# A change to a kernel

A Trainium2 kernel in Tile. Each change is traced through the code before it is run; then its result is given, and at the end why.

## The inputs

From the reference program:

~~~python
D_MODEL = 1024
BATCH = 1
SEQ = 1024
DEPTH = 1
N_BRANCH = 4
MIX_WIDTH = D_MODEL // 4
S5_GROUP_CH = 16
S5_GROUPS = MIX_WIDTH // S5_GROUP_CH
S5_STATE = 64
SGU_CHUNK = 128
SGU_GROUPS = MIX_WIDTH // 64
DN_HEAD_DIM = 64
DN_HEADS = MIX_WIDTH // DN_HEAD_DIM
DN_CONV = 4
DN_CHUNK = 64
DIFF_V_DIM = 64
DIFF_HEADS = MIX_WIDTH // DIFF_V_DIM
DIFF_QK_DIM = DIFF_V_DIM // 2
ATTN_BLOCK = 128
D_FF = 2816
FFN_CONV = 3
EPS = 1e-6
IN_SIZES = (
    MIX_WIDTH,
    2 * MIX_WIDTH,
    3 * MIX_WIDTH,
    MIX_WIDTH,
    DN_HEADS,
    DN_HEADS,
    MIX_WIDTH,
    MIX_WIDTH,
    MIX_WIDTH,
    N_BRANCH * D_MODEL,
)
N_IN = sum(IN_SIZES)
IN_SPLITS = tuple(int(s) for s in np.cumsum(IN_SIZES)[:-1])
kernel_name = 'hybrid_parallel_gated_block'
_first_inputs = setup_inputs
_narrow_inputs = setup_inputs
~~~

The reference program's inputs, by name, type and shape:

~~~text
x: float32 [1, 1024, 1024]
norm_mix_g: float32 [1, 1024]
w_in: float32 [1, 1024, 6664]
s5_lam_re: float32 [1, 16, 64]
s5_lam_im: float32 [1, 16, 64]
s5_log_step: float32 [1, 16]
s5_b_re: float32 [1, 16, 64, 16]
s5_b_im: float32 [1, 16, 64, 16]
s5_c_re: float32 [1, 16, 16, 64]
s5_c_im: float32 [1, 16, 16, 64]
s5_d: float32 [1, 256]
s5_w_glu: float32 [1, 256, 256]
s5_b_glu: float32 [1, 256]
sgu_norm_g: float32 [1, 256]
sgu_w_s: float32 [1, 4, 128, 128]
sgu_b_s: float32 [1, 4, 128]
dn_conv_w: float32 [1, 4, 768]
dn_a_log: float32 [1, 4]
dn_dt_bias: float32 [1, 4]
dn_norm_g: float32 [1, 64]
diff_lq1: float32 [1, 32]
diff_lk1: float32 [1, 32]
diff_lq2: float32 [1, 32]
diff_lk2: float32 [1, 32]
diff_norm_g: float32 [1, 64]
w_br_s5: float32 [1, 256, 1024]
w_br_sgu: float32 [1, 256, 1024]
w_br_dn: float32 [1, 256, 1024]
w_br_diff: float32 [1, 256, 1024]
w_out: float32 [1, 1024, 1024]
norm_ffn_g: float32 [1, 1024]
ffn_w_up: float32 [1, 1024, 5632]
ffn_conv_w: float32 [1, 3, 5632]
ffn_conv_b: float32 [1, 5632]
ffn_w_down: float32 [1, 2816, 1024]
norm_final_g: float32 [1024]
~~~

## The kernel

This version passes the check below. Parts that the changes do not touch are left out, as marked.

~~~python
import itertools
import math
from contextlib import ExitStack
import numpy as np
import concourse.bass as bass
import concourse.tile as tile
from concourse import mybir
from concourse._compat import with_exitstack
F32 = mybir.dt.float32
F32R = mybir.dt.float32r
BF16 = mybir.dt.bfloat16
I32 = mybir.dt.int32
AF = mybir.ActivationFunctionType
ALU = mybir.AluOpType
AX = mybir.AxisListType
PSUM = bass.MemoryType.PSUM
DRAM = bass.MemoryType.DRAM
P = 128
L = 1024
NK = 8
EPS = 1e-6
NEG = -1.0e30
GELU_C = math.sqrt(2.0 / math.pi)
LAM_INIT = 0.8 - 0.6 * math.exp(-0.3 * 0)
N_FF = 22
S5_G = 16
S5_NG = 2
SLOPES = [2.0 ** (-8.0 * (h + 1) / 4) for h in range(4)]
# ... lines 29 to 35 left out
    same = row // 64 == col // 64
# ... lines 37 to 51 left out
def alibi_rows():
    t = np.arange(L)
    k = np.zeros((9, L), np.float32)
    k[0] = t % 128
    q = np.zeros((4, 9, L), np.float32)
    for j in range(8):
        k[1 + j] = t // 128 == j
        for h in range(4):
            q[h, 1 + j] = -SLOPES[h] * 128.0 * (t // 128 - j)
    for h in range(4):
        q[h, 0] = SLOPES[h]
    return k, q
class Builder:
    def __init__(self, ctx, tc, a, out):
        self.ctx, self.tc, self.nc, self.a, self.out = ctx, tc, tc.nc, a, out
        self.n = 0
        self.owed = 0.0
        self.lo_pool = False
        self.queue = iter(())
    def pool(self, stack, name, bufs=1, space=None, side=None):
        kw = {} if space is None else {"space": space}
        if side is not None:
            kw["side"] = side
        return stack.enter_context(self.tc.tile_pool(name=name, bufs=bufs, **kw))
    def mark(self, name):
        self.fill(FILL.get(name, 0.0))
    def fill(self, us):
        self.owed += us
        while self.owed > 0.0:
            with self.tc.high_priority(offset=-BEHIND):
                got = next(self.queue, None)
            if got is None:
                self.owed = 0.0
                break
            self.owed -= got
    def t(self, pool, shape, dt=F32, tag=None, bufs=None):
        self.n += 1
        kw = {} if bufs is None else {"bufs": bufs}
        return pool.tile(list(shape), dt, tag=tag, name=f"{tag}_{self.n}", **kw)
    def psums(self, stack, name, **bufs):
        self.pp = self.pool(stack, name, space=PSUM)
        self.pb = bufs
    def ps(self, tag="ps"):
        if tag not in self.pb:
            tag = "ps"
        return self.t(self.pp, [P, L if tag == "p2" else 512], F32, tag, self.pb[tag])
    def copy_to(self, eng, out, in_):
        if eng is self.nc.scalar:
            eng.copy(out, in_)
        else:
            eng.tensor_copy(out, in_)
    def split(self, hi, lo, src, e_hi=None, e_lo=None):
        self.copy_to(e_hi or self.nc.scalar, hi, src)
        (e_lo or self.nc.vector).tensor_tensor(lo, src, hi.bitcast(F32), op=ALU.subtract)
    def load_block(self, src, e_hi=None, e_lo=None, n=8, tag="w", step=8, bufs=(2, 2)):
        raw = self.t(self.wp, [P, 8, 128], F32, tag + "raw", bufs[0])
        self.nc.sync.dma_start(raw[:, :n, :], src)
        out = []
        for k0 in range(0, n, step):
            m = min(step, n - k0)
            hi = self.t(self.wp, [P, step, 128], F32R, tag + "hi", bufs[1])
            lo = self.t(self.wp, [P, step, 128], F32R, tag + "lo", bufs[1])
            self.split(hi[:, :m, :], lo[:, :m, :], raw[:, k0:k0 + m, :], e_hi, e_lo)
            out += [(hi[:, k, :], lo[:, k, :]) for k in range(m)]
        return out
    def mm3(self, out, pairs):
        n, last = 0, 3 * len(pairs) - 1
        for wh, wl, xh, xl in pairs:
            for w, x in ((wh, xh), (wl, xh), (wh, xl)):
                self.nc.tensor.matmul(out, w, x, start=n == 0, stop=n == last)
                n += 1
    def dense(self, w, x, evac, ps=None, width=L):
        for a in range(0, width, 512):
            s = slice(a, a + 512)
            o = ps() if ps else self.ps("pd")
            self.mm3(o, [(wh, wl, x[0][:, k, s], x[1][:, k, s]) for k, (wh, wl) in enumerate(w)])
            evac(s, o)
    def project(self, blk, evac, gate=False):
        e_lo = self.nc.gpsimd
        if gate:
            w = self.load_block(self.a["w_in"][blk], e_lo=e_lo, tag="g", step=4, bufs=(1, 2))
            ps = lambda: self.t(self.pg, [P, 512], F32, "pg", 2)
        else:
            w = self.load_block(self.a["w_in"][blk], e_lo=e_lo if self.lo_pool else None, step=4, bufs=(1, 3))
            ps = None
        self.dense(w, (self.h_hi, self.h_lo), evac, ps)
    def scaled(self, out, ps, s, sc=None):
        r = self.rt[:ps.shape[0], s]
        if sc is None:
            self.nc.vector.tensor_tensor(out, ps, r, op=ALU.mult)
        else:
            self.nc.vector.scalar_tensor_tensor(out, ps, sc, r, op0=ALU.mult, op1=ALU.mult)
    def rsqrt(self, pool, v, shape, tag):
        nc = self.nc
        y = self.t(pool, shape, F32, tag + "y")
        a = self.t(pool, shape, F32, tag + "a")
        nc.vector.tensor_scalar(a.bitcast(I32), v.bitcast(I32), 1, None, op0=ALU.logical_shift_right)
        nc.vector.tensor_scalar(y.bitcast(I32), a.bitcast(I32), -1.0, float(0x5F3759DF), op0=ALU.mult, op1=ALU.add)
        for _ in range(3):
            nc.vector.tensor_tensor(a, y, y, op=ALU.mult)
            nc.vector.scalar_tensor_tensor(a, a, -0.5, v, op0=ALU.mult, op1=ALU.mult)
            nc.vector.scalar_tensor_tensor(y, a, 1.5, y, op0=ALU.add, op1=ALU.mult)
        return y
# ... lines 155 to 169 left out
    def sincos_small(self, pool, th, shape, tag):
# ... lines 171 to 201 left out
        return t1, t2
    def norm_split(self, pool, x, g, hi, lo, ssq, first, e_add):
        nc = self.nc
        nc.scalar.activation(hi, x, AF.Copy, scale=g)
        nc.vector.scalar_tensor_tensor(lo, x, g, hi.bitcast(F32), op0=ALU.mult, op1=ALU.subtract)
        if first:
            nc.scalar.activation(ssq, x, AF.Square)
        else:
            sq = self.t(pool, ssq.shape, F32, "rms_sq", 2)
            nc.scalar.activation(sq, x, AF.Square)
            e_add.tensor_tensor(ssq, ssq, sq, op=ALU.add)
    def rms_scale(self, out, ssq, pool):
        n = out.shape[1]
        ps = self.ps()
        self.nc.tensor.matmul(ps[:, :n], self.mean_w, ssq, start=True, stop=True)
        self.rsqrt_act(out, ps[:, :n], 1.0, pool)
    def rsqrt_act(self, out, ps, sc, pool, tag="rms_t", bufs=1):
        nc = self.nc
        am = self.t(pool, [P, 2, out.shape[1]], F32, tag, bufs)
        a, m = am[:, 0], am[:, 1]
        nc.vector.tensor_scalar(m, ps, sc, EPS, op0=ALU.mult, op1=ALU.add)
        nc.scalar.activation(a, m, AF.Ln)
        nc.scalar.activation(out, a, AF.Exp, scale=-0.5)
        nc.vector.tensor_tensor(a, out, out, op=ALU.mult)
        nc.vector.scalar_tensor_tensor(a, a, -0.5, m, op0=ALU.mult, op1=ALU.mult)
        nc.vector.scalar_tensor_tensor(out, a, 1.5, out, op0=ALU.add, op1=ALU.mult)
    def setup(self):
        nc, tc, ctx = self.nc, self.tc, self.ctx
        self.cp = self.pool(ctx, "const", side="left")
        self.dp = self.pool(ctx, "dram", space=DRAM)
        self.c = self.t(self.cp, [P, C_END], F32, "consts")
        self.ident = self.c[:, C_ID:C_ID + 128]
        self.mean_w = self.t(self.cp, [P, 128], F32, "meanw")
        nc.vector.memset(self.mean_w, 1.0 / 1024)
        self.eps_col = self.t(self.cp, [P, 1], F32, "epscol")
        nc.vector.memset(self.eps_col, EPS)
        self.cols = self.t(self.cp, [P, self.a["cols"].shape[1]], F32, "cols")
        self.rt = self.t(self.cp, [P, L], F32, "rt")
    def col(self, name, n=None):
        o, w = COLS[name]
        return self.cols[:, o:o + w]
    def norm_in(self):
        nc = self.nc
        with ExitStack() as st:
            xp = self.pool(st, "xin", side="right")
            ssq, xs = [], []
# ... lines 248 to 262 left out
    def dn_scalars(self, keep, pool):
# ... lines 264 to 289 left out
        S = [P, 8, 4]
# ... lines 291 to 319 left out
        pg = self.ps()
        nc.tensor.matmul(pg[:, 0:32], self.d[:, D_TRI64:D_TRI64 + 128], gf, start=True, stop=True)
        nc.tensor.matmul(pg[:, 32:64], self.c[:, C_BLK64:C_BLK64 + 128], gf, start=True, stop=True)
        G = self.t(cp, [P, 2, 8, 4], F32, "G")
        nc.vector.tensor_copy(G.rearrange("p a m h -> p (a m h)"), pg[:, 0:64])
# ... lines 325 to 330 left out
    def conv(self, c, t, s, halo, w, b=None):
        nc = self.nc
        n = halo.shape[1]
        if b is None:
            nc.scalar.activation(c[:, s], t, AF.Copy, scale=w[:, n:n + 1])
        else:
            nc.scalar.activation(c[:, s], t, AF.Identity, scale=w[:, n:n + 1], bias=b)
        for d in range(1, n + 1):
# ... lines 339 to 351 left out
        def evac(s, ps):
            t = self.t(pool, [P, 512], F32, "silt", 1)
            self.scaled(t, ps, s)
            self.conv(c, t, s, halo, cw)
            nc.scalar.activation(t, c[:, s], AF.Tanh, scale=0.5)
            nc.vector.scalar_tensor_tensor(c[:, s], t, 1.0, c[:, s], op0=ALU.add, op1=ALU.mult)
        self.project(B_DN + blk, evac)
        return c
    def dn_convs(self, pool, pr):
        return [self.dn_conv(pool, b, tag) for b, tag in ((pr, "sq"), (2 + pr, "sk"), (4 + pr, "sv"))]
    def to_tokens(self, src, f):
        pt = self.ps()
        for i in range(4):
            m = 4 * f + i
            self.nc.tensor.transpose(pt[:, 128 * i:128 * i + 128], src[:, 128 * m:128 * m + 128], self.ident)
        return pt
    def dn_pair(self, pool, pr, src):
# ... lines 369 to 372 left out
        S = [P, 8, 2]
# ... lines 374 to 416 left out
        for i in range(6):
            dst = (pt if i < 4 else pt2)[0:32, 128 * (i % 4):128 * (i % 4) + 128]
            nc.tensor.transpose(dst, qd[:, i].rearrange("p a m h -> p (a m h)"), self.ident)
        delta = self.d[0:32, D_DELTA:D_DELTA + 8]
        def row(i):
            src = (pt if i < 4 else pt2)[0:32, 128 * (i % 4):128 * (i % 4) + 128]
            r = self.t(pool, [32, 8, 128], F32R, "row", 2)
            v.tensor_tensor(r, src.unsqueeze(1).to_broadcast([32, 8, 128]), delta.unsqueeze(2).to_broadcast([32, 8, 128]), op=ALU.mult)
            return r.rearrange("p m t -> p (m t)")
        def spread(sel, r, f):
            ps = self.ps()
            nc.tensor.matmul(ps, self.sel[0:32, 128 * sel:128 * sel + 128], r[:, 512 * f:512 * f + 512], start=True, stop=True)
            return ps
        wq = self.t(pool, [P, 8, 256], F32, "WQ")
# ... lines 431 to 436 left out
        pgl = self.ps()
        nc.tensor.matmul(pgl[:, 0:16], self.sel[0:32, 0:128], r.rearrange("p m c -> p (m c)"), start=True, stop=True)
        v.tensor_copy(gl, pgl[:, 0:16])
        for i, src in ((3, sk), (0, sq), (1, sq), (2, sk)):
# ... lines 441 to 448 left out
        E = self.t(pool, [P, 2, 8, 128], F32, "E")
        LT = self.t(pool, [P, 2, 8, 128], F32, "LT")
# ... lines 451 to 461 left out
        for hh in range(2):
            hp = slice(64 * hh, 64 * hh + 64)
            for m2 in range(4):
                ps = self.ps()
                for i in range(2):
                    m = 2 * m2 + i
                    nc.tensor.matmul(ps[:, 256 * i:256 * i + 256], sk[hp, 128 * m:128 * m + 128],
                                     kq[hp, m].rearrange("p a t -> p (a t)"), start=True, stop=True)
                p4 = ps.rearrange("p (m a t) -> p m a t", m=2, a=2)
                ms = slice(2 * m2, 2 * m2 + 2)
                v.tensor_tensor(LT[:, hh, ms, :], p4[:, :, 0, :], E[:, hh, ms, :], op=ALU.mult)
                v.tensor_tensor(E[:, hh, ms, :], p4[:, :, 1, :], E[:, hh, ms, :], op=ALU.mult)
        AT = E
        ahead = None if pr else self.dn_convs(pool, 1)
        self.mark("inv1")
        ld = self.t(self.dp, [4, 32, 16, 32], F32, "dnL", 2)
        xd = self.t(self.dp, [4, 16, 32, 32], F32, "dnX", 2)
        Ls = self.t(pool, [64, 32, 32], F32, "row", 2)
        X = self.t(pool, [64, 32, 32], F32, "row", 2)
# ... lines 481 to 506 left out
        for hh in range(2):
            for f in range(2):
                ms = range(4 * f, 4 * f + 4)
                sl = slice(4 * f, 4 * f + 4)
                p1 = self.ps()
                for i, m in enumerate(ms):
                    nc.tensor.matmul(p1[:, 128 * i:128 * i + 128], Di[:, 8 * hh + m, :], rk_tile[:, m, :, hh, :], start=True, stop=True)
                yw = self.t(pool, [P, 2, 512], F32, "row", 2)
                y, w = yw[:, 0], yw[:, 1]
                nc.scalar.copy(y, p1)
                p2 = self.ps()
                for i, m in enumerate(ms):
                    nc.tensor.matmul(p2[:, 128 * i:128 * i + 128], LT16[:, 8 * hh + m, :], y[:, 128 * i:128 * i + 128], start=True, stop=True)
                nc.scalar.copy(w, p2)
                p3 = self.ps()
                for i, m in enumerate(ms):
                    nc.tensor.matmul(p3[:, 128 * i:128 * i + 128], Di[:, 8 * hh + m, :], w[:, 128 * i:128 * i + 128], start=True, stop=True)
                v.tensor_tensor(rk_tile[:, sl, :, hh, :], y.rearrange("p (m a d) -> p m a d", m=4, a=2),
                                p3.rearrange("p (m a d) -> p m a d", m=4, a=2), op=ALU.subtract)
# ... lines 526 to 538 left out
        for ch in range(16):
# ... lines 540 to 543 left out
            p1 = self.ps()
            nc.tensor.matmul(p1[:, 0:128], wq[:, m, 128 * hf:128 * hf + 128], St, start=True, stop=True)
            v.tensor_tensor(u, u, p1[rows, 0:128], op=ALU.subtract)
            nc.scalar.copy(o[rows, m, :], p1[other, 0:128])
            p2 = self.ps()
            nc.tensor.matmul(p2[:, 0:128], kdec[rows, m].rearrange("p h d -> p (h d)"), u, start=True, stop=True)
            for hh in range(2):
                hp = slice(64 * hh, 64 * hh + 64)
                v.scalar_tensor_tensor(St[hp, hp], St[hp, hp], gl[hp, ch:ch + 1], p2[hp, hp], op0=ALU.mult, op1=ALU.add)
        self.mark("av")
        for f in range(2):
            ps = self.ps()
            for i in range(4):
                for hh in range(2):
                    c0 = 128 * i + 64 * hh
                    nc.tensor.matmul(ps[:, c0:c0 + 64], AT[:, hh, 4 * f + i, :], rk_tile[:, 4 * f + i, 0, hh, :], start=True, stop=True)
            sl = slice(4 * f, 4 * f + 4)
            v.tensor_tensor(o[:, sl, :], o[:, sl, :], ps.rearrange("p (m d) -> p m d", m=4), op=ALU.add)
# ... lines 562 to 571 left out
        def gate_z(s, ps):
            t = self.t(pool, [P, 512], F32, "silt", 1)
            self.scaled(zs[:, s], ps, s, 0.5)
            nc.scalar.activation(t, zs[:, s], AF.Tanh)
            v.scalar_tensor_tensor(zs[:, s], t, 1.0, zs[:, s], op0=ALU.add, op1=ALU.mult)
        self.project(B_Z + pr, gate_z)
        y = self.t(pool, [P, L], F32, "row", 2)
        for f in range(2):
            s = slice(512 * f, 512 * f + 512)
            pt = self.to_tokens(o.rearrange("p m d -> p (m d)"), f)
            v.scalar_tensor_tensor(y[:, s], pt, self.col("dn_norm_g"), zs[:, s], op0=ALU.mult, op1=ALU.mult)
        nc.sync.dma_start(self.ydram[2][:, pr, :], y)
        return ahead
    def gelu2(self, pool, out, src, tag, n=L):
        nc = self.nc
        t = self.t(pool, [P, n], F32, tag, 1)
        nc.scalar.activation(t, src, AF.Square)
        nc.vector.tensor_scalar(t, t, 0.044715 * GELU_C, GELU_C, op0=ALU.mult, op1=ALU.add)
        nc.vector.tensor_tensor(t, t, src, op=ALU.mult)
        nc.scalar.activation(t, t, AF.Tanh)
        nc.vector.scalar_tensor_tensor(out, t, 1.0, src, op0=ALU.add, op1=ALU.mult)
    def sgu(self):
        with ExitStack() as st:
            yield from self.sgu_in(self.pool(st, "sgu", side="right"))
    def sgu_in(self, pool):
        nc = self.nc
        v = nc.vector
        ws = self.t(pool, [P, 4, 128], F32, "ws")
        nc.sync.dma_start(ws, self.a["sgu_w"])
        tri = self.t(pool, [P, 128], F32, "tri")
        nc.sync.dma_start(tri, self.a["tri"])
        nc.gpsimd.tensor_tensor(ws, ws, tri.unsqueeze(1).to_broadcast([P, 4, 128]), op=ALU.mult)
        bs = self.t(pool, [P, 2, 128], F32, "bs")
        nc.sync.dma_start(bs, self.a["sgu_b"])
        gv, gu = [], []
        def gelu(g):
            def evac(s, ps):
                self.scaled(g[:, s], ps, s)
                self.gelu2(pool, g[:, s], g[:, s], "gt", 512)
            return evac
        for b in range(2):
            g = self.t(pool, [P, L], F32, f"gv{b}")
            self.project(B_SGU + 2 + b, gelu(g))
            gv.append(g)
            yield 10.4
        vt = self.t(pool, [P, 8, 256], F32, "vt")
        st = self.t(pool, [P, 8, 6], F32, "bnst")
        mv = self.t(pool, [P, 8, 2], F32, "bnmv")
        for m2 in range(4):
            pt = self.ps()
            for i in range(2):
                m = 2 * m2 + i
                for b in range(2):
                    c0 = 256 * i + 128 * b
                    nc.tensor.transpose(pt[:, c0:c0 + 128], gv[b][:, 128 * m:128 * m + 128], self.ident)
            nc.scalar.copy(vt[:, 2 * m2:2 * m2 + 2, :], pt.rearrange("p (m c) -> p m c", m=2))
            for i in range(2):
                m = 2 * m2 + i
                v.bn_stats(st[:, m, :], vt[:, m, :])
                v.bn_aggr(mv[:, m, :], st[:, m, :])
            yield 0.5
        va = self.t(pool, [P, 8], F32, "lnv")
        v.tensor_scalar(va, mv[:, :, 1], 1.0, 4 * EPS, op0=ALU.mult, op1=ALU.add)
        rs = self.rsqrt(pool, va, [P, 8], "lnr")
        for m in range(8):
            v.tensor_scalar(vt[:, m, :], vt[:, m, :], mv[:, m, 0:1], rs[:, m:m + 1], op0=ALU.subtract, op1=ALU.mult)
        for b in range(2):
            g = self.t(pool, [P, L], F32, f"gv{b}")
            self.project(B_SGU + b, gelu(g))
            gu.append(g)
            yield 10.4
        for b in range(2):
            for f in range(2):
                ps = self.ps()
                for i in range(4):
                    for h in range(2):
                        g = 2 * b + h
                        nc.tensor.matmul(ps[64 * h:64 * h + 64, 128 * i:128 * i + 128], vt[:, 4 * f + i, 64 * g:64 * g + 64], ws[:, g, :], start=True, stop=True)
                s = slice(512 * f, 512 * f + 512)
                t = self.t(pool, [P, 4, 128], F32, "gt", 1)
                v.scalar_tensor_tensor(t, ps.rearrange("p (n t) -> p n t", n=4), self.col("sgu_norm_g")[:, b:b + 1],
                                       bs[:, b, :].unsqueeze(1).to_broadcast([P, 4, 128]), op0=ALU.mult, op1=ALU.add)
                v.scalar_tensor_tensor(gu[b][:, s], t.rearrange("p n t -> p (n t)"), 0.5, gu[b][:, s], op0=ALU.mult, op1=ALU.mult)
            nc.sync.dma_start(self.ydram[1][:, b, :], gu[b])
            yield 3.5
    def diff_in(self):
        nc = self.nc
        self.qkdram = {}
        self.vdram = []
        with ExitStack() as st:
            pool = self.pool(st, "dqk", side="right")
            for w, blk in (("q", B_DQ), ("k", B_DK), ("v", B_DV), ("v", B_DV + 1), ("q", B_DQ + 1), ("k", B_DK + 1)):
                b = blk % 2
                if w == "v":
                    d = self.t(self.dp, [P, L], F32, f"dv{b}")
                    self.vdram.append(d)
                else:
                    d = self.t(self.dp, [2, P, L], F32, f"dq{w}{b}")
                    self.qkdram[w, b] = d
                def evac(s, ps):
                    f = self.t(pool, [P, 512], F32, "qf", 2)
                    self.scaled(f, ps, s, 32.0 ** -0.5 if w == "q" else None)
                    if w == "v":
                        nc.sync.dma_start(d[:, s], f)
                        return
                    hi, lo = self.t(pool, [P, 512], F32R, "qh", 2), self.t(pool, [P, 512], F32R, "ql", 2)
                    self.split(hi, lo, f, nc.scalar, nc.gpsimd)
                    nc.sync.dma_start(d[0][:, s], hi.bitcast(F32))
                    nc.sync.dma_start(d[1][:, s], lo.bitcast(F32))
                self.project(blk, evac)
                yield 10.4
    def diff(self, pool):
        nc = self.nc
        v = nc.vector
        lq = self.t(pool, [P, 2, 2, 32], F32, "lq")
        nc.sync.dma_start(lq, self.a["diff_l"])
        lp = self.t(pool, [P, 2, 32], F32, "lp")
        ls = self.t(pool, [P, 2], F32, "ls")
        v.tensor_tensor(lp, lq[:, 0], lq[:, 1], op=ALU.mult)
        v.tensor_reduce(ls, lp, axis=AX.X, op=ALU.add)
        le = self.exp_small(pool, ls, [P, 2], "le")
        nlam = self.t(pool, [P, 1], F32, "nlam")
        v.tensor_tensor(nlam, le[:, 1:2], le[:, 0:1], op=ALU.subtract)
        v.tensor_scalar(nlam, nlam, -LAM_INIT, None, op0=ALU.add)
        idb = self.t(pool, [P, 128], BF16, "idb")
        cmb = self.t(pool, [P, 128], BF16, "cmb")
        v.tensor_copy(idb, self.ident)
        v.tensor_copy(cmb, self.c[:, C_CAUSAL:C_CAUSAL + 128])
        vh = self.t(pool, [P, 8, 4, 128], F32R, "vhl")
        for b in range(2):
            vf = self.t(pool, [P, L], F32, "qkf", 1)
            nc.sync.dma_start(vf, self.vdram[b])
            for f in range(2):
                pt = self.to_tokens(vf, f).rearrange("p (m h d) -> p m h d", m=4, h=2)
                sl = slice(4 * f, 4 * f + 4)
                hi = vh[:, sl, 2 * b:2 * b + 2, 0:64]
                nc.scalar.copy(hi, pt)
                v.tensor_tensor(vh[:, sl, 2 * b:2 * b + 2, 64:128], pt, hi.bitcast(F32), op=ALU.subtract)
        self.lo_pool = True
        stk = [self.diff_prep(pool, 0)]
        for h in range(4):
            b, hl = divmod(h, 2)
            if hl == 0:
                ob = self.t(pool, [P, L], F32, "ob", 1)
            self.diff_head(pool, h, stk[b], hl, vh, nlam, idb, cmb, ob)
            if h == 0:
                stk.append(self.diff_prep(pool, 1))
            if hl:
                self.diff_norm(pool, b, ob)
    def diff_prep(self, pool, b):
        nc = self.nc
        v = nc.vector
        stk = {}
        for w in "qk":
            hl = self.qkdram[w, b]
            parts = (0, 0, 1) if w == "q" else (0, 1, 0)
            for hm in range(4):
                s = self.t(pool, [105, L], F32R, f"stk{w}{hm}", 1)
                g = self.t(pool, [105, L], F32, "stg", 2)
                for i, x in enumerate(parts):
                    nc.sync.dma_start(g[32 * i:32 * i + 32, :], hl[x][32 * hm:32 * hm + 32, :])
                nc.sync.dma_start(g[96:105, :], self.a["alibi_q"][2 * b + hm // 2] if w == "q" else self.a["alibi_k"])
                nc.scalar.copy(s, g)
                stk[w, hm] = s
        return stk
    def diff_norm(self, pool, b, ob):
        nc = self.nc
        v = nc.vector
        y = self.t(pool, [P, L], F32, "qkf", 1)
        for f in range(2):
            s = slice(512 * f, 512 * f + 512)
            sq = self.t(pool, [P, 512], F32, "dnr", 1)
            nc.scalar.activation(sq, ob[:, s], AF.Square)
            ps = self.ps()
            nc.tensor.matmul(ps, self.c[:, C_BLK64:C_BLK64 + 128], sq, start=True, stop=True)
            r = self.t(pool, [P, 512], F32, "dnr", 1)
            self.rsqrt_act(r, ps, 1.0 / 64, pool, "stg", 2)
            v.tensor_tensor(r, r, ob[:, s], op=ALU.mult)
            v.tensor_scalar(y[:, s], r, self.col("diff_norm_g"), 1.0 - LAM_INIT, op0=ALU.mult, op1=ALU.mult)
        nc.sync.dma_start(self.ydram[3][:, b, :], y)
    def diff_head(self, pool, h, stk, hl, vh, nlam, idb, cmb, ob):
        nc = self.nc
        v = nc.vector
        for j in range(4):
            tiles = []
            for g in range((2 * j + 5) // 4):
                tiles.append((self.t(pool, [P, 4, 256], F32R, "pth", 2), self.t(pool, [P, 4, 256], F32R, "ptl", 2)))
            for i in (2 * j, 2 * j + 1):
                nk = 128 * (i + 1)
                sums = self.t(pool, [P, 2], F32, "dsum", 2)
                mx = self.t(pool, [P, 2], F32, "dmx", 2)
                pm = [self.t(pool, [P, L], F32, f"p{mp}", 2) for mp in range(2)]
                if i < 4:
                    both = self.ps("p2")
                    sc = [both[:, 0:nk], both[:, 512:512 + nk]]
                else:
                    sc = [None, None]
                for mp in range(2):
                    q, k = stk["q", 2 * hl + mp], stk["k", 2 * hl + mp]
                    if i >= 4:
                        sc[mp] = self.ps("p2")[:, 0:nk]
                    for k0 in range(0, nk, 512):
                        k1 = min(k0 + 512, nk)
                        diag = k1 == nk
                        nc.tensor.matmul(sc[mp][:, k0:k1], q[:, 128 * i:128 * i + 128], k[:, k0:k1], start=True, stop=not diag)
                        if diag:
                            nc.tensor.matmul(sc[mp][:, nk - 128:nk], idb, cmb, start=False, stop=True)
                    if i >= 4:
                        v.tensor_reduce(mx[:, mp:mp + 1], sc[mp], axis=AX.X, op=ALU.max, negate=True)
                    elif mp:
                        v.tensor_reduce(mx, both.rearrange("p (a k) -> p a k", a=2)[:, :, 0:nk], axis=AX.X, op=ALU.max, negate=True)
                for mp in range(2):
                    nc.scalar.activation(pm[mp][:, 0:nk], sc[mp], AF.Exp, bias=mx[:, mp:mp + 1], accum_out=sums[:, mp:mp + 1])
                rl = self.t(pool, [P, 2], F32, "drl", 2)
                v.reciprocal(rl, sums)
                v.tensor_tensor(rl[:, 1:2], rl[:, 1:2], nlam, op=ALU.mult)
                p0, p1 = pm
                v.tensor_scalar(p0[:, 0:nk], p0[:, 0:nk], rl[:, 0:1], None, op0=ALU.mult)
                v.scalar_tensor_tensor(p0[:, 0:nk], p1[:, 0:nk], rl[:, 1:2], p0[:, 0:nk], op0=ALU.mult, op1=ALU.add)
                c = slice(128 * (i % 2), 128 * (i % 2) + 128)
                for g in range(i // 4 + 1):
                    n = min(4, i + 1 - 4 * g)
                    pt = self.ps()
                    for kb in range(n):
                        c0 = 512 * g + 128 * kb
                        nc.tensor.transpose(pt[:, 128 * kb:128 * kb + 128], p0[:, c0:c0 + 128], self.ident)
                    p3 = pt[:, 0:128 * n].rearrange("p (k t) -> p k t", t=128)
                    hi, lo = tiles[g][0][:, 0:n, c], tiles[g][1][:, 0:n, c]
                    nc.scalar.copy(hi, p3)
                    v.tensor_tensor(lo, p3, hi.bitcast(F32), op=ALU.subtract)
            last = 2 * j + 1
            po = self.ps()
            for kb in range(last + 1):
                c0 = 128 if kb == last else 0
                for x in tiles[kb // 4]:
                    nc.tensor.matmul(po[:, c0:256], vh[:, kb, h, :], x[:, kb % 4, c0:256],
                                     start=kb == 0 and x is tiles[0][0], stop=kb == last and x is tiles[kb // 4][1])
            t = self.t(pool, [64, 256], F32, "pvt", 1)
            nc.scalar.copy(t, po[64:128, 0:256])
            v.tensor_tensor(ob[64 * hl:64 * hl + 64, 256 * j:256 * j + 256], po[0:64, 0:256], t, op=ALU.add)
    def s5_params(self, pool, keep):
        nc = self.nc
        v = nc.vector
        S = [P, S5_G]
        raw = self.t(pool, [P, 3, S5_G], F32, "s5raw")
        nc.sync.dma_start(raw, self.a["s5_lam"])
        bc = self.t(keep, [P, 4, S5_G, 16], F32, "s5bc")
        nc.sync.dma_start(bc, self.a["s5_bc"])
        lr, li = raw[:, 0], raw[:, 1]
        step = self.exp_small(pool, raw[:, 2], S, "se")
        x, th = self.t(pool, S, F32, "s5x"), self.t(pool, S, F32, "s5th")
        v.tensor_tensor(x, lr, step, op=ALU.mult)
        v.tensor_tensor(th, li, step, op=ALU.mult)
        er = self.exp_small(pool, x, S, "sr")
        ct, stn = self.sincos_small(pool, th, S, "sc")
        pr, pi = self.t(keep, [P, S5_G, 9], F32, "s5pr"), self.t(keep, [P, S5_G, 9], F32, "s5pi")
# ... lines 828 to 880 left out
        for n in (16, 8):
# ... lines 882 to 885 left out
            while m < n:
                sh = [P, S5_G, m]
                cr, ci = sr.unsqueeze(2).to_broadcast(sh), si.unsqueeze(2).to_broadcast(sh)
                t1, t2 = (self.t(pool, [P, S5_G, 8], F32, f"s5v{i}")[:, :, 0:m] for i in range(2))
                lo, hi = slice(0, m), slice(m, 2 * m)
                v.tensor_tensor(t1, tr[:, :, lo], cr, op=ALU.mult)
                v.tensor_tensor(t2, ti[:, :, lo], ci, op=ALU.mult)
                v.tensor_tensor(tr[:, :, hi], t1, t2, op=ALU.subtract)
                v.tensor_tensor(t1, tr[:, :, lo], ci, op=ALU.mult)
                v.tensor_tensor(t2, ti[:, :, lo], cr, op=ALU.mult)
                v.tensor_tensor(ti[:, :, hi], t1, t2, op=ALU.add)
                sr, si = self.csquare(pool, sr, si, S, f"s5q{n}{m}", a)
                m *= 2
            ph += [tr, ti]
        self.s5p = dict(pr=pr, pi=pi, b1=b1, b2=b2, c1=bc[:, 2], c2=bc[:, 3], r8=r8, ph=ph)
    def csquare(self, pool, re, im, shape, tag, tmp):
        v = self.nc.vector
        tr, ti = self.t(pool, shape, F32, tag + "r"), self.t(pool, shape, F32, tag + "i")
        v.tensor_tensor(tmp, im, im, op=ALU.mult)
        v.tensor_tensor(tr, re, re, op=ALU.mult)
        v.tensor_tensor(tr, tr, tmp, op=ALU.subtract)
        v.scalar_tensor_tensor(ti, re, 2.0, im, op0=ALU.mult, op1=ALU.mult)
        return tr, ti
    def s5_groups(self, pool, g0, NG, udram, zdram):
# ... lines 910 to 913 left out
        U = self.t(pool, [P, NG, 128], F32, "U")
# ... lines 915 to 918 left out
        def table(src1, src2, p0, n, step, sign, tag, eng):
            sh = [P, NG, n, 16]
            w = self.t(pool, [P, NG, n, 16], F32, tag)
            t = self.t(pool, [P, NG, n, 16], F32, "s5tt")
            if step < 0:
                ra, ia = pr[:, :, p0::-1], pi[:, :, p0::-1]
            else:
                ra, ia = pr[:, :, p0:p0 + n], pi[:, :, p0:p0 + n]
            eng.tensor_tensor(w, ra.unsqueeze(3).to_broadcast(sh), src1.unsqueeze(2).to_broadcast(sh), op=ALU.mult)
            eng.tensor_tensor(t, ia.unsqueeze(3).to_broadcast(sh), src2.unsqueeze(2).to_broadcast(sh), op=ALU.mult)
            eng.tensor_tensor(w, w, t, op=ALU.add if sign > 0 else ALU.subtract)
            return w
        b1, b2, c1, c2 = (p[n][:, gs, :] for n in ("b1", "b2", "c1", "c2"))
        W1 = table(b1, b2, 7, 8, -1, 1, "sA", v)
        W2 = table(b2, b1, 7, 8, -1, -1, "sB", v)
        NA = table(c1, c2, 0, 9, 1, 1, "NA", v)
        NB = table(c2, c1, 0, 9, 1, -1, "NB", v)
# ... lines 936 to 944 left out
        for g in range(NG):
            nc.tensor.matmul(pk[0:16, 128 * g:128 * g + 128], b1[:, g, :], NA[:, g, 0:8, :].rearrange("p t h -> p (t h)"), start=True, stop=True)
        K = self.t(pool, [16, NG, 8, 16], F32, "sH")
        v.tensor_copy(K.rearrange("p g t h -> p (g t h)"), pk[0:16, 0:128 * NG])
# ... lines 949 to 952 left out
        M = self.t(pool, [P, NG, 128], F32, "M")
# ... lines 954 to 957 left out
        CT, ST = self.t(pool, [P, NG, 128], F32, "sA"), self.t(pool, [P, NG, 128], F32, "sB")
        tt = self.t(pool, [P, NG, 128], F32, "s5tt")
        lr, li, hr, hi = (x[:, gs, :] for x in p["ph"])
        sh = [P, NG, 8, 16]
        v4 = lambda x: x.rearrange("p g (a b) -> p g a b", a=8)
        lr, li = (x.unsqueeze(2).to_broadcast(sh) for x in (lr, li))
        hr, hi = (x.unsqueeze(3).to_broadcast(sh) for x in (hr, hi))
        g_.tensor_tensor(v4(CT), lr, hr, op=ALU.mult)
        g_.tensor_tensor(v4(tt), li, hi, op=ALU.mult)
        g_.tensor_tensor(CT, CT, tt, op=ALU.subtract)
        g_.tensor_tensor(v4(ST), lr, hi, op=ALU.mult)
        g_.tensor_tensor(v4(tt), li, hr, op=ALU.mult)
        g_.tensor_tensor(ST, ST, tt, op=ALU.add)
# ... lines 971 to 976 left out
        for x, tab, dst in ((wt[0], CT, z), (wt[1], ST, z2)):
            pv = self.ps()
            for g in range(NG):
                nc.tensor.matmul(pv[:, 128 * g:128 * g + 128], x[:, g, :], U[:, g, :], start=True, stop=True)
            v.tensor_tensor(dst, pv[:, 0:128 * NG].rearrange("p (g c) -> p g c", g=NG), tab, op=ALU.mult)
        v.tensor_tensor(z, z, z2, op=ALU.add)
# ... lines 983 to 988 left out
        py = self.ps()
        for g in range(NG):
            o = py[:, 128 * g:128 * g + 128]
            nc.tensor.matmul(o, M[:, g, :], U[:, g, :], start=True, stop=False)
            nc.tensor.matmul(o, NA[:, g, 1:9, :].rearrange("p t h -> p (t h)"), P1[:, g, :], start=False, stop=False)
            nc.tensor.matmul(o, NB[:, g, 1:9, :].rearrange("p t h -> p (t h)"), P2[:, g, :], start=False, stop=True)
        y = self.t(pool, [P, NG, 128], F32, "zin")
        self.gelu2(pool, y.rearrange(f), py[:, 0:128 * NG], "zin2", 128 * NG)
# ... lines 997 to 999 left out
    def s5(self):
        nc = self.nc
        v = nc.vector
        NG = S5_NG
        udram = self.t(self.dp, [256, 8, 128], F32, "s5u")
        zdram = self.t(self.dp, [256, 8, 128], F32, "s5z")
        for b in range(2):
            with ExitStack() as st:
                u = self.t(self.pool(st, "s5u", side="right"), [P, 8, 128], F32, "u")
                def evac(s, ps):
                    c = slice(s.start // 8, s.stop // 8)
                    v.tensor_tensor(u[:, :, c], ps.rearrange("p (c t) -> p t c", t=8), self.rt[:, s].rearrange("p (c t) -> p t c", t=8), op=ALU.mult)
                self.project(B_S5 + b, evac)
                nc.sync.dma_start(udram[128 * b:128 * b + 128], u)
            yield 10.4
        with ExitStack() as st:
            keep = self.pool(st, "s5k", side="right")
            with ExitStack() as st2:
                self.s5_params(self.pool(st2, "s5p", side="right"), keep)
            yield 0.1
            pool = self.pool(st, "s5", side="right")
            for g0 in range(0, S5_G, NG):
                yield from self.s5_groups(pool, g0, NG, udram, zdram)
                yield 1.5
        with ExitStack() as st:
            pool = self.pool(st, "s5b", side="right")
            w = self.load_block(self.a["s5_glu"], n=4, step=4, bufs=(1, 3))
# ... lines 1027 to 1047 left out
    def gate(self, i):
        nc = self.nc
        def evac(s, ps):
            t = self.t(self.gp, [P, 512], F32, "gate", 3)
            self.scaled(t, ps, s)
            nc.scalar.activation(t, t, AF.Tanh, scale=0.5)
            nc.sync.dma_start(self.gdram[i][:, s], t)
        self.project(B_GATE + i, evac, gate=True)
    def merge(self, mp, mh, ml):
        nc = self.nc
        v = nc.vector
        with ExitStack() as st:
            pool = self.pool(st, "merge", side="right")
            acc = [self.t(mp, [P, L], F32, f"mg{c}") for c in range(8)]
            for b in range(4):
# ... lines 1063 to 1068 left out
                for c in range(8):
# ... lines 1070 to 1073 left out
                    def evac(s, ps):
                        if b == 0:
                            v.scalar_tensor_tensor(acc[c][:, s], g[:, s], 1.0, ps, op0=ALU.add, op1=ALU.mult)
                        else:
                            v.scalar_tensor_tensor(g[:, s], g[:, s], 1.0, ps, op0=ALU.add, op1=ALU.mult)
                            (v if (b + c) % 2 or b == 3 else nc.gpsimd).tensor_tensor(acc[c][:, s], acc[c][:, s], g[:, s], op=ALU.add)
                        if b == 3:
                            self.split(mh[:, c, s], ml[:, c, s], acc[c][:, s], nc.scalar, nc.gpsimd if c % 2 else v)
                    self.dense(w[2 * (c % 4):2 * (c % 4) + 2], (yh, yl), evac)
    def build(self):
        nc, ctx = self.nc, self.ctx
        self.setup()
        self.ydram = self.branch_buffers()
        self.gdram = self.t(self.dp, [32, P, L], F32, "gates")
        with ExitStack() as s0:
            self.wp = self.pool(s0, "w", side="left")
            self.gp = self.pool(s0, "gate", side="left")
# ... lines 1091 to 1093 left out
            self.pg = self.pool(s0, "psumg", space=PSUM)
            with ExitStack() as s1:
                self.psums(s1, "psuma", pd=2, ps=4)
                self.norm_in()
                with ExitStack() as s2:
                    dn = self.pool(s2, "dn", side="right")
                    if "dn" in PARTS:
                        with ExitStack() as s3:
                            self.dn_scalars(dn, self.pool(s3, "dns", side="right"))
                    rest = itertools.chain(self.s5() if "s5" in PARTS else (), self.diff_in() if "diff" in PARTS else (), self.sgu() if "sgu" in PARTS else ())
                    self.queue = rest
                    if "dn" in PARTS:
# ... lines 1106 to 1108 left out
                    for _ in rest:
                        pass
            with ExitStack() as s1:
                self.psums(s1, "psumb", p2=2, ps=2)
                if "diff" in PARTS:
# ... lines 1114 to 1120 left out
        self.psums(ctx, "psumc", pd=4, ps=4)
        with ExitStack() as s0:
            pool = self.pool(s0, "mhl", side="left")
            mh, ml = self.t(pool, [P, NK, L], F32R, "mh"), self.t(pool, [P, NK, L], F32R, "ml")
            self.merge(mp, mh, ml)
            x2 = self.w_out(mp, mh, ml)
        with ExitStack() as s1:
            self.ffn(s1, x2)
    def branch_buffers(self):
        return [self.t(self.dp, [P, 2, L], F32, f"ybr{b}") for b in range(4)]
    def w_out(self, mp, mh, ml):
        nc = self.nc
# ... lines 1133 to 1144 left out
            def evac(s, ps):
                x = x2[c][:, s]
                v.scalar_tensor_tensor(x, ps, 0.5, x, op0=ALU.mult, op1=ALU.add)
                self.norm_split(tp, x, g, h2[0][:, c, s], h2[1][:, c, s], ssq[:, s], c == 0, nc.gpsimd)
# ... lines 1149 to 1154 left out
    def up_conv(self, pool, blk, tag):
        w = self.load_block(self.a["w_up"][blk], self.nc.scalar, self.nc.gpsimd if blk % 2 else self.nc.vector)
        cw = self.col("ffn_conv_w")[:, 3 * blk:3 * blk + 3]
        c = self.t(pool, [P, L], F32, tag, 2)
        halo = self.t(pool, [P, 2], F32, "halo", 2)
        def evac(s, ps):
            t = self.t(self.tp, [P, 512], F32, "upt", 2)
            self.scaled(t, ps, s)
            self.conv(c, t, s, halo, cw, self.col("ffn_conv_b")[:, blk:blk + 1])
        self.dense(w, (self.h_hi, self.h_lo), evac)
        return c
    def ffn(self, st, x2):
# ... lines 1167 to 1170 left out
        slots = {}
        def up(i):
            val = self.up_conv(gp, i, "cv")
            gate = self.up_conv(gp, N_FF + i, "cg")
            hi, lo = self.t(gp, [P, L], F32R, "ghi", 6), self.t(gp, [P, L], F32R, "glo", 6)
            for f in range(2):
                s = slice(512 * f, 512 * f + 512)
                t = self.t(self.tp, [P, 512], F32, "upt", 2)
                nc.scalar.activation(t, gate[:, s], AF.Tanh, scale=0.5)
                v.scalar_tensor_tensor(gate[:, s], t, 1.0, gate[:, s], op0=ALU.add, op1=ALU.mult)
                v.tensor_tensor(val[:, s], val[:, s], gate[:, s], op=ALU.mult)
                self.split(hi[:, s], lo[:, s], val[:, s], nc.scalar, nc.gpsimd)
            slots[i] = hi, lo
        def down(g, finish=None):
            i0, i1 = groups[g]
            n = i1 - i0
            def part(c, s):
                w = self.load_block(self.a["w_down"][c][:, i0:i1, :], nc.scalar, nc.gpsimd, n=n)
                for a in range(s.start, s.stop, 512):
                    q = slice(a, a + 512)
                    ps = self.ps()
                    self.mm3(ps, [(*w[k], slots[i0 + k][0][:, q], slots[i0 + k][1][:, q]) for k in range(n)])
                    v.scalar_tensor_tensor(x2[c][:, q], ps, 0.5, x2[c][:, q], op0=ALU.mult, op1=ALU.add)
            if finish is None:
                for c in range(NK):
                    part(c, slice(0, L))
            else:
                for f in range(2):
                    s = slice(512 * f, 512 * f + 512)
                    finish(s, part)
        def finish(s, part):
            ssq = self.t(gp, [P, 512], F32, "cg", 2)
            for c in range(NK):
                part(c, s)
                if c == 0:
                    nc.scalar.activation(ssq, x2[c][:, s], AF.Square)
                else:
                    sq = self.t(gp, [P, 512], F32, "cv", 2)
                    nc.scalar.activation(sq, x2[c][:, s], AF.Square)
                    v.tensor_tensor(ssq, ssq, sq, op=ALU.add)
            r = self.rt[:, s]
            self.rms_scale(r, ssq, self.tp)
            for c in range(NK):
                v.scalar_tensor_tensor(x2[c][:, s], x2[c][:, s], self.col("norm_final_g")[:, c:c + 1], r, op0=ALU.mult, op1=ALU.mult)
                nc.sync.dma_start(self.out[:, c, s], x2[c][:, s])
        ready = 0
        for i in range(N_FF):
            up(i)
            if ready < len(groups) and i == groups[ready][1]:
                down(ready)
                ready += 1
        down(len(groups) - 1, finish)
BEHIND = 600
FILL = {"spread": 5, "gram": 5, "inv1": 10, "subst": 25, "inv2": 5, "solve": 8, "chunk": 1.6, "av": 5, "out": 5, "s5q": 5, "s5t": 10, "s5s": 12, "s5g": 10, "diff": 0.94}
PARTS = {"dn", "s5", "sgu", "diff", "ffn"}
COLS = {}
def lay_out(i):
    f = {k: np.asarray(x) for k, x in i.items()}
    w = f["w_in"][0]
    o_ab = 256 + 512 + 768 + 256
    blocks = lambda m, k: np.ascontiguousarray(m.reshape(k, P, -1, P).transpose(2, 1, 0, 3))
    main = np.concatenate([w[:, :o_ab], w[:, o_ab + 8:]], axis=1)
    a = {}
    a["consts"], a["dn_consts"], a["tri"] = constants()
    a["alibi_k"], a["alibi_q"] = alibi_rows()
    a["xT"] = f["x"][0].T.reshape(NK, P, L).transpose(1, 0, 2)
    a["w_in"] = blocks(main, 8)
    a["w_ab"] = w[:, o_ab:o_ab + 8].reshape(8, P, 8).transpose(1, 0, 2)
    a["w_out"] = blocks(f["w_out"][0], 8)
    a["w_up"] = blocks(f["ffn_w_up"][0], 8)
    a["w_down"] = blocks(f["ffn_w_down"][0], N_FF)
    a["w_br"] = np.stack([blocks(f[n][0], 2).reshape(2, 4, P, 2, P).transpose(0, 2, 1, 3, 4).reshape(2, P, 8, P)
                          for n in ("w_br_s5", "w_br_sgu", "w_br_dn", "w_br_diff")])
    a["sgu_w"] = f["sgu_w_s"][0].transpose(2, 0, 1)
    a["sgu_b"] = np.repeat(f["sgu_b_s"][0].reshape(2, 2, 128), 64, axis=1).transpose(1, 0, 2)
    l = np.stack([np.stack([f["diff_lq1"][0], f["diff_lq2"][0]]), np.stack([f["diff_lk1"][0], f["diff_lk2"][0]])])
    a["diff_l"] = np.broadcast_to(l, (P, 2, 2, 32))
    two = lambda x, y: np.concatenate([x, y], axis=0)
    lr, li, ls = f["s5_lam_re"][0].T, f["s5_lam_im"][0].T, np.broadcast_to(f["s5_log_step"][0], (P, S5_G))
    a["s5_lam"] = np.stack([two(lr, lr), two(li, li), ls], axis=1)
    br, bi = f["s5_b_re"][0].transpose(1, 0, 2), f["s5_b_im"][0].transpose(1, 0, 2)
    cr, ci = f["s5_c_re"][0].transpose(2, 0, 1), f["s5_c_im"][0].transpose(2, 0, 1)
    a["s5_bc"] = np.stack([two(br, bi), two(bi, br), two(cr, ci), two(ci, cr)], axis=1)
    a["s5_glu"] = f["s5_w_glu"][0].reshape(2, P, 2, P).transpose(1, 0, 2, 3).reshape(P, 4, P)
    chunks = lambda x: x.reshape(-1, P).T
    taps = lambda x: x.reshape(x.shape[0], -1, P).transpose(2, 1, 0).reshape(P, -1)
    rows = lambda x: np.broadcast_to(x, (P, x.shape[0]))
    d = f["s5_d"][0].reshape(S5_G, 16).T
    cols = {
        "norm_mix_g": chunks(f["norm_mix_g"][0]), "norm_ffn_g": chunks(f["norm_ffn_g"][0]),
        "norm_final_g": chunks(f["norm_final_g"]), "dn_conv_w": taps(f["dn_conv_w"][0]),
        "dn_norm_g": np.tile(f["dn_norm_g"][0], 2)[:, None], "diff_norm_g": np.tile(f["diff_norm_g"][0], 2)[:, None],
        "sgu_norm_g": chunks(f["sgu_norm_g"][0]), "s5_b_glu": chunks(f["s5_b_glu"][0]), "s5_d": np.tile(d, (8, 1)),
        "dt_bias": rows(f["dn_dt_bias"][0]), "a_log": rows(f["dn_a_log"][0]),
        "ffn_conv_w": taps(f["ffn_conv_w"][0]), "ffn_conv_b": chunks(f["ffn_conv_b"][0]),
    }
    o = 0
    for n, x in cols.items():
        COLS[n] = (o, x.shape[1])
        o += x.shape[1]
    a["cols"] = np.concatenate(list(cols.values()), axis=1)
    return {k: np.ascontiguousarray(x) for k, x in a.items()}
@with_exitstack
def tile_hybrid_block(ctx, tc, a, out):
    Builder(ctx, tc, a, out).build()
def kernel(**inputs):
    import concourse.bacc as bacc
    from concourse.bass_utils import run_bass_kernel_spmd
    nc = bacc.Bacc("TRN2", target_bir_lowering=False, num_devices=1)
    arrays = {f"in_{k}_dram": x for k, x in lay_out(inputs).items()}
    args = {n[3:-5]: nc.dram_tensor(n, x.shape, mybir.dt.from_np(x.dtype), kind="ExternalInput").ap() for n, x in arrays.items()}
    out = nc.dram_tensor("out_0_dram", (P, NK, L), F32, kind="ExternalOutput").ap()
    with tile.TileContext(nc, schedule_with_timeline_sim=True) as tc:
        tile_hybrid_block(tc, args, out)
    r = run_bass_kernel_spmd(nc, [arrays], core_ids=[0])
    got = r.results[0]["out_0_dram"]
    return np.ascontiguousarray(got.transpose(2, 1, 0).reshape(1, L, 1024))
~~~

## The check

Each version is built for the chip and then run in the instruction-level simulator with its race detector on. The run must end, and the outputs must be finite and agree with the reference within bounds. A version can fail by a data race, a semaphore race, a deadlock, NaN or inf, wrong values, a read of memory that it has not written, or a refusal by the build. The simulator fills memory that was never written with NaN and refuses most reads of bytes that still belong to an earlier tile. Tile gives a tile its slot at its first write; tiles of one tag take their slots in the order in which the code first writes them, while other ready work may be reordered; a deadlock over slots is found when the kernel is built.

## Change 1, to the kernel above

~~~diff
--- before.py
+++ after.py
@@ -1280,7 +1280,7 @@
     arrays = {f"in_{k}_dram": x for k, x in lay_out(inputs).items()}
     args = {n[3:-5]: nc.dram_tensor(n, x.shape, mybir.dt.from_np(x.dtype), kind="ExternalInput").ap() for n, x in arrays.items()}
     out = nc.dram_tensor("out_0_dram", (P, NK, L), F32, kind="ExternalOutput").ap()
-    with tile.TileContext(nc, schedule_with_timeline_sim=True) as tc:
+    with tile.TileContext(nc, linearize=True) as tc:
         tile_hybrid_block(tc, args, out)
     r = run_bass_kernel_spmd(nc, [arrays], core_ids=[0])
     got = r.results[0]["out_0_dram"]
~~~

### Trace

1. The diff has one hunk. In `kernel`, `tile.TileContext(nc, schedule_with_timeline_sim=True)` becomes `tile.TileContext(nc, linearize=True)`. No tile, tag, shape, bank, index or semaphore line changes. What changes is how instructions are ordered: the timeline-driven choice among ready work goes away, and by its name the new flag keeps instructions in traced order. The Trainium skill does not say what the flag does, so this reading rests on the name.

2. New operands: none. Each engine op keeps its operands and memories, and no pool grows. PSUM in the diff phase is `p2` 2 tiles of 4 KiB (4 banks), `ps` 2 banks, `pg` 2 banks, which makes 8 of 8 as before. Space closes.

3. Question: does traced order itself respect slot reuse? A slot frees only after every accessor of its old tile. If traced code first-writes a new tile before the old tile's last read, with `bufs` used up, a scheduler that may reorder can run the read first, while fixed order cannot. So each tag needs its last read traced before the reusing write.

4. `project` and `dense` under `psuma`: `pd` has 2 slots. `mm3` fills one and `evac(s, o)` reads it before the next `self.ps("pd")`. First half is slot 0, second half slot 1, next block slot 0 after its evac. Closed by `evac(s, o)` inside the loop.

5. `sgu_in`: `gv0` and `gv1` have one slot each. The transposes read `gv[b]` for m2=0..3, and only then does the second `for b in range(2)` write new `gv{b}` tiles. Later reads use `gu`, the new ones. In order.

6. `diff_norm`: `dnr` has one slot. `sq` is read by the `C_BLK64` matmul, then `r` is first written inside `rsqrt_act` by the Exp. The next f writes `sq` after `v.tensor_scalar(y[:, s], r, ...)`. In order, as is `qkf`: `vf` is finished by the `vh` split before `y`.

7. `diff_head`: `pth`/`ptl` have 2 slots; j=0,1 take one tile, j=2,3 take two. The `po` matmuls of j=1 read theirs before j=2 writes. `p2` at i=7 holds two tiles, read by the Exps before head h+1. In order.

8. Now the tags `stk{w}{hm}`, with `s = self.t(pool, [105, L], F32R, f"stk{w}{hm}", 1)`: one slot for each of 8 tags. `stk = [self.diff_prep(pool, 0)]` writes `stkq0..3` and `stkk0..3` for b=0 through `nc.scalar.copy(s, g)`.
   - h=0: b=0, hl=0. `stk["q", 2 * hl + mp]` reads hm 0 and 1.
   - Then `if h == 0: stk.append(self.diff_prep(pool, 1))` traces the b=1 copies for hm 0..3, in the same tags.
   - h=1: b=0, hl=1. `self.diff_head(pool, h, stk[b], hl, ...)` reads hm 2 and 3 of `stk[0]`.

9. Is the b=1 copy into `stkq2` traced ahead of those reads? Yes: it comes from prep after h=0, and the h=1 matmuls come later. For `stkq0` and `stkq1` the old tiles were last read at h=0, so those copies go through. For `stkq2`, the old tile still has h=1 readers, `nc.tensor.matmul(sc[mp][:, k0:k1], q[...], k[...])`. Its one slot cannot be released until they run.

10. Under the old mode this resolves. The b=1 copy of `stkq2` waits, the h=1 head does not depend on it and goes ahead, then the slot frees. The `stg` tag (2 slots) next fills with waiting `g` tiles; `diff_norm` for b=0, which also uses `stg`, follows h=1, and h=1 uses no `stg`. No cycle there.

11. Under traced order, the copy of b=1 `stkq2` must come before the h=1 matmuls, and its slot needs those matmuls finished. Each waits on the other. No printed line breaks this: `bufs` is 1, `h == 0` is the condition, and `stk[b]` with b=0 is really used at h=1. That is a cycle over a slot, found at build. `stkk2` has the same shape.

12. Other places: in `ffn`, `down(ready)` is traced after `up(i)` with i equal to the group's end, with 6 slots of `ghi`. The group sizes are in left out lines, so whether this holds in order is open. Work pulled in by `mark` also touches left out dn lines. Either could only add the same kind of stall. Extra ordering creates no race, and values do not change.

13. Weighing: the `stkq2` cycle is certain if the flag fixes traced order, and is met before any run. The remaining doubt is the flag's exact meaning. The forecast is a deadlock over slots while the kernel is built.

Verdict before the run: it deadlocks (chance of passing: 7 in 100).

### Result

The version deadlocked.

~~~text
DeadlockException: Deadlock detected!
Tile stkq2_1018_4826 (needed by I-4832, InstTensorCopy from kernel.py::734) is waiting for a slot of tag 'stkq2' of pool 'diff' (bufs=1); all of that tag's slots are held by stkq2_917_4477.
If the tiles on a line above must be live at the same time, raise bufs= for their tag or give some of them another tag.
  line 1283, in kernel: with tile.TileContext(nc, linearize=True) as tc:
~~~

## Trying a fix

Steps 9 and 11 found this: `stkq2_1018_4826` is the b=1 tile waiting for the one slot that `stkq2_917_4477`, the b=0 tile, holds until head h=1 is traced. The repair traces the second `diff_prep` after that head, which needs no added SBUF.

~~~diff
--- before.py
+++ after.py
@@ -715,5 +715,5 @@
                 ob = self.t(pool, [P, L], F32, "ob", 1)
             self.diff_head(pool, h, stk[b], hl, vh, nlam, idb, cmb, ob)
-            if h == 0:
+            if h == 1:
                 stk.append(self.diff_prep(pool, 1))
             if hl:
~~~

After h=1 no code reads `stk[0]`, so all eight `stk` slots are free when prep 1 writes them, and `stk[1]` exists before h=2. `diff_norm` then takes `stg` slots already copied out. No space is added. The build had not got past I-4832, so a same-shaped stall may still be hidden in the merge or in `ffn`, where `up(i)` precedes `down(ready)` on 6 `ghi` slots; group sizes up to 5 fit. That is the main doubt. Chance of passing: 80 in 100.

The patched version passed the check.

The run confirms the move under `linearize=True`; the patched version was not run on a chip. It cures the fault for the check, and gives up tracing pair 1's loads and copies ahead of head 1. A second slot for the hm 2 and 3 tags would cost 16 KiB per partition, more than the pools open in the diff phase leave free. "holds until head h=1 is traced" is inexact: the slot frees once that head's matmuls have read the tile.

## Why change 1 failed

Under fixed order, the last use of a tile in a full tag must be traced before the write that reuses its slot. The rule comes from the code together with the message. The same lines stand in the kernel that passed, where the scheduler could place head 1's ready work ahead of the waiting copy; that freedom alone protected them.

On a chip. The build stops while the instructions are being ordered, so no program exists and nothing reaches a chip.

The trace in hindsight. The forecast of a deadlock was right. Steps 8, 9 and 11 decided it, and they hold. Recounted: `p2` 4 banks, `ps` 2 and `pg` 2 make 8; `range((2 * j + 5) // 4)` gives 1, 1, 2, 2 tiles. Steps 1 and 11 rested on a guess at the flag's meaning from its name, which the results bear out. Step 12 left the `ffn` groups and the `mark` work open because their lines are left out; the patched version passed with the flag kept, so neither stalls under fixed order.

To carry over. When a change makes Tile keep the traced order, check for each tag with all slots in use that every use of the old tile is traced before the first write of the tile that takes its slot, above all where a prefetch such as `diff_prep(pool, 1)` is issued early.
